# A change to a kernel

A Trainium2 kernel in Tile. Each change is traced through the code before it is run; then its result is given, and at the end why.

## The inputs

From the reference program:

~~~python
D_MODEL = 1024
BATCH = 1
SEQ = 256
DEPTH = 4
N_MIXERS = 3
PLE_DIM = 256
D_FF = 4 * D_MODEL
EPS = 1e-6
NEG_INF = -1e30
S5_GROUP = 16
S5_GROUPS = D_MODEL // S5_GROUP
S5_STATE = 64
S5_CHUNK = 128
FOX_HEADS = 16
FOX_HEAD_DIM = D_MODEL // FOX_HEADS
FOX_IN = 3 * D_MODEL + FOX_HEADS
Q_BLOCK = 128
GLA_HEADS = 4
GLA_KD = D_MODEL // 2
GLA_VD = D_MODEL
GLA_DK = GLA_KD // GLA_HEADS
GLA_DV = GLA_VD // GLA_HEADS
GLA_RANK = 16
GLA_GATE_NORM = 16.0
GLA_CHUNK = 64
GLA_IN = 2 * GLA_KD + 2 * GLA_VD + GLA_RANK
N_A = (DEPTH + 2) // 3
N_B = (DEPTH + 1) // 3
N_C = DEPTH // 3
kernel_name = "hybrid_s5_fox_gla_trunk"
_drawn_inputs = setup_inputs
def setup_inputs(seed: int = 0) -> dict:
    key = jax.random.key(seed)
    ks = iter(jax.random.split(key, 40))
    f32 = jnp.float32
    def nrm(shape, scale):
        return jax.random.normal(next(ks), shape, f32) * scale
    def gain(shape):
        return 1.0 + nrm(shape, 0.02)
    D = D_MODEL
    inputs = {}
    inputs['x'] = nrm((BATCH, SEQ, D), 1.0)
    inputs['p'] = nrm((DEPTH, BATCH, SEQ, PLE_DIM), 1.0)
    inputs['norm_mix'] = gain((DEPTH, D))
    inputs['norm_mlp'] = gain((DEPTH, D))
    inputs['norm_ple'] = gain((DEPTH, D))
    inputs['s5_w_in'] = nrm((N_A, D, D), D ** -0.5)
    inputs['s5_lam_re'] = -0.5 + nrm((N_A, S5_GROUPS, S5_STATE), 0.01)
    inputs['s5_lam_im'] = (math.pi * jnp.arange(S5_STATE, dtype=f32))[None, None, :] + nrm((N_A, S5_GROUPS, S5_STATE), 0.01)
    inputs['s5_log_dt'] = jax.random.uniform(next(ks), (N_A, S5_GROUPS), f32, minval=math.log(1e-3), maxval=math.log(1e-1))
    inputs['s5_b_re'] = nrm((N_A, S5_GROUPS, S5_STATE, S5_GROUP), (2 * S5_GROUP) ** -0.5)
    inputs['s5_b_im'] = nrm((N_A, S5_GROUPS, S5_STATE, S5_GROUP), (2 * S5_GROUP) ** -0.5)
    inputs['s5_c_re'] = nrm((N_A, S5_GROUPS, S5_GROUP, S5_STATE), (S5_STATE) ** -0.5)
    inputs['s5_c_im'] = nrm((N_A, S5_GROUPS, S5_GROUP, S5_STATE), (S5_STATE) ** -0.5)
    inputs['s5_d'] = nrm((N_A, D), 1.0)
    inputs['s5_w_glu'] = nrm((N_A, D, 2 * D), D ** -0.5)
    inputs['s5_w_out'] = nrm((N_A, D, D), D ** -0.5)
    inputs['fox_w_in'] = nrm((N_B, D, FOX_IN), D ** -0.5)
    inputs['fox_b_f'] = jax.random.uniform(next(ks), (N_B, FOX_HEADS), f32, minval=1.0, maxval=5.0)
    inputs['fox_w_out'] = nrm((N_B, D, D), D ** -0.5)
    inputs['gla_w_in'] = nrm((N_C, D, GLA_IN), D ** -0.5)
    inputs['gla_w_g2'] = nrm((N_C, GLA_RANK, GLA_KD), GLA_RANK ** -0.5)
    inputs['gla_b_g'] = nrm((N_C, GLA_KD), 0.1)
    inputs['gla_norm'] = gain((N_C, GLA_VD))
    inputs['gla_w_out'] = nrm((N_C, GLA_VD, D), GLA_VD ** -0.5)
    inputs['mlp_w1'] = nrm((DEPTH, D, D_FF), D ** -0.5)
    inputs['mlp_w2'] = nrm((DEPTH, D_FF, D), D_FF ** -0.5)
    inputs['ple_proj'] = nrm((DEPTH, PLE_DIM, D), PLE_DIM ** -0.5)
    inputs['ple_gate'] = nrm((DEPTH, D, D), D ** -0.5)
    inputs['final_norm'] = gain((D,))
    return inputs
def setup_inputs(seed=0):
    import zlib
    import numpy as np
    out = dict(_drawn_inputs(seed))
    spreads = {}
    factors = {'norm_mix': 3.358,
     'norm_ple': 8.0,
     's5_lam_re': 8.0,
     'gla_b_g': 4.121,
     'gla_norm': 8.0,
     'final_norm': 2.745}
    for name, (base, spread) in spreads.items():
        noise = np.random.default_rng([zlib.crc32(name.encode()), seed]).standard_normal(out[name].shape)
        drawn = base * np.exp(spread * noise) if base else spread * noise
        out[name] = __import__('jax').numpy.asarray(drawn.astype(out[name].dtype))
    for name, factor in factors.items():
        out[name] = (out[name] * factor).astype(out[name].dtype)
    return out
~~~

## The kernel

This version passes the check below. Parts that the changes do not touch are left out, as marked.

~~~python
# ... lines 1 to 5 stand in the diff
from concourse.masks import make_identity
from concourse._compat import with_exitstack
F32 = mybir.dt.float32
F32R = mybir.dt.float32r
BF16 = mybir.dt.bfloat16
AF = mybir.ActivationFunctionType
ALU = mybir.AluOpType
AX = mybir.AxisListType
PSUM = bass.MemoryType.PSUM
# ... lines 15 to 25 stand in the diff
    left, parts = 2.0 * math.pi, []
    for bits in (12, 12, 24):
        m, e = math.frexp(left)
        c = math.ldexp(round(m * 2 ** bits), e - bits)
        parts.append(float(np.float32(c)))
        left -= parts[-1]
    return parts
TURN = _turn()
def drain(steps):
    while True:
        try:
            next(steps)
        except StopIteration as e:
            return e.value
class Trunk:
    def __init__(self, ctx, tc, A):
        self.tc, self.nc, self.A = tc, tc.nc, A
# ... lines 43 to 45 left out
        self.wp = pool("wp", bufs=4)
        self.sc = pool("sc", bufs=2)
        self.dram = pool("dram", bufs=1, space=bass.MemoryType.DRAM)
        self.sm = pool("sm", bufs=4)
        self.pp = pool("pp", bufs=4, space=PSUM)
        self.kept = self.ahead = self.last_unit = None
        self.lo_after = []
        self.pp_done = {}
        P = 128
        const = lambda name, shape, dt=F32: self.const.tile(shape, dt, name=name)
        self.lam = self.s5_load(0)
        self.gains = const("gains", [P, 3 * DEPTH + 1, 8])
        nc.sync.dma_start(self.gains, A["gains"])
        self.HH = [const(f"h{k}", [P, 2, T]) for k in range(4)]
        self.H = [self.HH[k // 2][:, k % 2] for k in range(8)]
        for k in range(4):
            nc.sync.dma_start(self.HH[k], A["xT"][k * 256:(k + 1) * 256, :].rearrange("(k p) t -> p k t", p=P))
        self.ident = const("ident", [P, P])
        make_identity(nc, self.ident)
        self.mhalf = const("mhalf", [P, 1])
        nc.gpsimd.memset(self.mhalf, -0.5)
        self.mean = const("mean", [P, 1])
        nc.gpsimd.memset(self.mean, 1.0 / D)
        self.ones = const("ones", [P, P])
        nc.gpsimd.memset(self.ones, 1.0)
        self.blk = const("blk", [P, 2])
# ... lines 72 to 78 stand in the diff
        nc.gpsimd.memset(self.zero, 0.0)
        self.halfpi = const("halfpi", [P, 1])
# ... lines 81 to 95 stand in the diff
    def t2(self, name, shape=(128, 512), dt=F32, tag="s2"):
        return self.sc.tile(list(shape), dt, name=name, tag=tag, bufs=BUFS[tag])
    def a2(self, name, shape=(128, 512), dt=F32):
        return self.t2(name, shape, dt, "a2")
    def g2(self, name, shape=(128, 512), dt=F32):
        return self.t2(name, shape, dt, "g2")
    def f2(self, name, shape=(128, 2, T), dt=F32):
        return self.t2(name, shape, dt, "s2")
    def t4(self, name, shape=(128, 1024), dt=F32, tag="m4"):
        return self.sc.tile(list(shape), dt, name=name, tag=tag, bufs=BUFS[tag])
    def small(self, name, shape, dt=F32, bufs=2):
        return self.sm.tile(list(shape), dt, name=name, bufs=bufs)
    def psum(self, shape=(128, 512), tag="wk"):
        return self.pp.tile(list(shape), F32, name=tag, tag=tag, bufs=BUFS[tag])
    def ktiles(self, name, n=8, tag="x4"):
        return [self.t4(name, (128, 2, 2, T), F32R, tag) for _ in range(n // 2)]
    def unit(self, src, nk, nc_, scale=None):
        nc = self.nc
        raw = self.wp.tile([128, nk, nc_], F32, name="raw", tag="raw", bufs=BUFS["raw"])
        self.last_unit = nc.sync.dma_start(raw, src.rearrange("(k p) n -> p k n", p=128))
        hi = self.wp.tile([128, nk, nc_], F32R, name="whi", tag="wh", bufs=BUFS["wh"])
        lo = self.wp.tile([128, nk, nc_], F32R, name="wlo", tag="wl", bufs=BUFS["wl"])
# ... lines 118 to 125 left out
    def units(self, w, nk, cb, scale=None):
        for k in range(0, nk, UK):
            yield k, self.unit(w[k * 128:(k + UK) * 128, cb * 512:(cb + 1) * 512], UK, 512, scale)
    def col(self, ps, x, hi, lo, first, last):
        mm = self.nc.tensor.matmul
        mm(ps, hi, x[:, 0], start=first, stop=False, skip_group_check=True)
        mm(ps, hi, x[:, 1], start=False, stop=False, skip_group_check=True)
        self.last_mm = mm(ps, lo, x[:, 0], start=False, stop=last, skip_group_check=True)
    def dense(self, x, w, evac, cbs=(0, 1), scale=None, mid=None, tags=("acc", "acc")):
        nk = 2 * len(x)
        i = 0
        for cb in cbs:
            ps = [self.psum((128, 2, T), tags[cb % 2]) for _ in range(2)]
            for k0, (hi, lo) in self.units(w, nk, cb, scale):
                self.pairs(ps, x, hi, lo, k0, k0 == 0, k0 + UK == nk)
                if mid and i in mid:
                    mid[i]()
                i += 1
            for n in range(2):
                evac(cb * 2 + n, ps[n])
    def pairs(self, ps, x, hi, lo, k, first, last):
        for n in range(4):
            s = slice(n * 128, (n + 1) * 128)
            for i in range(UK):
                self.col(ps[n // 2][:, n % 2], x[(k + i) // 2][:, (k + i) % 2], hi[:, i, s], lo[:, i, s], first and i == n % 2 == 0,
                         last and i == UK - 1)
# ... lines 152 to 160 left out
    def banks(self, tags):
        return [self.psum((128, 2, T), t) for t in tags]
# ... lines 163 to 167 left out
    def rows(self, x, w, cb, evac):
        mm = self.nc.tensor.matmul
        nk = 2 * len(x)
        ps = [self.psum(tag="acc") for _ in range(2)]
        for k0, (hi, lo) in self.units(w, nk, cb):
            for half in range(2):
                t = slice(half * 128, (half + 1) * 128)
                for k in range(UK):
                    a = x[(k0 + k) // 2][:, (k0 + k) % 2]
                    mm(ps[half], a[:, 0, t], hi[:, k], start=k0 + k == 0, stop=False)
                    mm(ps[half], a[:, 0, t], lo[:, k], start=False, stop=False)
# ... lines 179 to 206 stand in the diff
    def split_T(self, src, dst, half, tag="wk"):
        ps = self.psum((128, 4, 128), tag)
        for j in range(4):
            self.nc.tensor.transpose(ps[:, j, :], src[:, j * 128:(j + 1) * 128], self.ident)
        t = slice(half * 128, (half + 1) * 128)
        for j in range(2):
            self.split(ps[:, 2 * j:2 * j + 2], dst[j][:, :, 0, t], dst[j][:, :, 1, t])
# ... lines 214 to 218 left out
    def out_proj(self, x, w):
        def evac(n, ps):
            self.nc.vector.tensor_tensor(self.HH[n], self.HH[n], ps, ALU.add)
        self.dense(x, w, evac, tags=("acc", "wk"))
# ... lines 223 to 230 left out
    def squares(self):
        nc = self.nc
        acc = None
        for k in range(4):
            sq = self.f2("sq")
            nc.scalar.activation(sq, self.HH[k], AF.Square)
            if k:
                nc.vector.tensor_tensor(acc, acc, sq, ALU.add)
            else:
# ... lines 240 to 252 stand in the diff
            if k % 2 == 0:
                sq = self.f2("sq")
                nc.scalar.activation(sq, self.HH[k // 2], AF.Square)
# ... lines 256 to 262 stand in the diff
        nc.vector.tensor_scalar(r, ps, EPS, None, ALU.add)
        if power == -1:
            nc.vector.reciprocal(r, r)
        else:
            nc.gpsimd.tensor_tensor(r, r, self.mhalf.broadcast_to([128, 2]), ALU.pow)
        return r
    def rstd(self, rows):
        nc = self.nc
        ps = self.psum((128, T))
        diag = self.t2("diag", (128, 2, 128))
        for half in range(2):
            nc.vector.tensor_scalar(diag[:, half], self.ident, rows[:, half:half + 1], None, ALU.mult)
        nc.tensor.matmul(ps, self.ones, diag.rearrange("p h t -> p (h t)"), start=True, stop=True)
        r = self.small("rstd", (128, T))
        nc.scalar.copy(r, ps)
        return r
    def scaled(self, row):
        nc = self.nc
        x = self.ktiles("x")
        for k in range(8):
            g = self.gains[:, row, k:k + 1]
            hi, lo = (x[k // 2][:, k % 2, i] for i in range(2))
            nc.scalar.activation(hi, self.H[k], AF.Identity, scale=g)
            nc.vector.scalar_tensor_tensor(lo, self.H[k], g, hi.bitcast(F32), ALU.mult, ALU.subtract)
        return x
    def mlp(self, l):
        nc, A = self.nc, self.A
        x = self.scaled(DEPTH + l)
        sq = self.squares()
        s = {}
        y = r2 = None
        def first(c):
# ... lines 295 to 302 left out
        def second(c, cb):
# ... lines 304 to 307 left out
            for k, (hi, lo) in self.units(A["mlp_w2"][l][c * 512:(c + 1) * 512], 4, cb):
                first, last = c % 4 == k == 0, c % 4 == 3 and k == 2
# ... lines 310 to 324 left out
        for i, step in enumerate(MLP.split()):
            c = int(step[1])
            if step[0] == "f":
                first(c)
                if c == 1:
                    rows = self.rstd_rows(sq, -1)
                if c == 2:
                    r2 = self.rstd(rows)
# ... lines 333 to 336 left out
    def ple_proj(self, l):
        nc, A = self.nc, self.A
        raw = self.a2("praw", (128, 2, T))
        self.load(raw, A["pT"][l].rearrange("(k p) t -> p k t", p=128))
        x = self.ktiles("p", 2, "c4")
        self.split(raw, x[0][:, :, 0], x[0][:, :, 1])
        out = [self.t4("pp", (128, 2, 2, T)) for _ in range(2)]
        self.dense(x, A["ple_proj"][l], lambda n, ps: nc.scalar.copy(out[n // 2][:, n % 2], ps))
        return [out[n // 2][:, n % 2] for n in range(4)]
    def plain_ple_proj(self, l):
# ... lines 347 to 366 stand in the diff
        x = self.scaled(2 * DEPTH + l)
        sq = self.squares()
        v = {}
        def rows():
            v["rows"] = self.rstd_rows(sq)
        def rstd():
            v["r"] = self.rstd(v["rows"])
        def gate(n, ps):
            z = self.t2("z", (128, 2, T))
            for i in (slice(0, 1), slice(1, 2)) if l == DEPTH - 1 and n > 1 else (slice(0, 2),):
                nc.vector.tensor_tensor(z[:, i], ps[:, i], v["r"].unsqueeze(1).broadcast_to([128, i.stop - i.start, T]), ALU.mult)
                nc.scalar.activation(z[:, i], z[:, i], AF.Sigmoid)
                nc.vector.tensor_tensor(z[:, i], z[:, i], pp[n][:, i], ALU.mult)
                nc.vector.tensor_tensor(self.HH[n][:, i], self.HH[n][:, i], z[:, i], ALU.add)
        self.dense(x, A["ple_gate"][l], gate, mid={1: rows, 2: rstd}, tags=("acc", "wk"))
    def side(self, x, w, out):
        nc = self.nc
        raw = self.t2("sraw", (128, 8, 16))
# ... lines 385 to 387 left out
        ps = self.psum((16, T))
        for k in range(8):
            self.col(ps, x[k // 2][:, k % 2], hl[:, 0, k], hl[:, 1, k], k == 0, k == 7)
        nc.scalar.copy(out, ps)
        return out
    def fox(self, l):
        nc, A = self.nc, self.A
        NH, HD = 16, 64
        x = self.scaled(l)
        sq = self.squares()
        bf = self.small("bf", [NH, 1], bufs=1)
# ... lines 399 to 404 stand in the diff
        nc.vector.tensor_scalar(f, f, bf, None, ALU.add)
        self.log_sigmoid((f, e))
        cf = self.a2("cf", (NH, 2, T))
        nc.gpsimd.memset(e, 1.0)
        nc.vector.tensor_tensor_scan(cf[:, 0], e, f, 0.0, ALU.mult, ALU.add)
        nc.vector.tensor_scalar(cf[:, 1], cf[:, 0], -1.0, None, ALU.mult)
        qk = [[self.t4("aug", (128, 2, 2, T)) for _ in range(4)] for i in range(2)]
# ... lines 412 to 448 left out
        for cb in range(2):
# ... lines 450 to 464 left out
    def gla(self, l):
        nc, A = self.nc, self.A
        NH, DK, DV = 4, 128, 256
        x = self.scaled(l)
        sq = self.squares()
# ... lines 470 to 475 left out
        rows = self.rstd_rows(sq)
# ... lines 477 to 491 left out
        last = chunks(cum)[:, :, :, 63:64]
        kd = self.small("kd", [128, NH, 4, 1])
        nc.scalar.activation(kd, last, AF.Exp, scale=1.0 / 16.0)
        e1, e2, e3 = (self.t4(n, (128, NH, T)) for n in ("e1", "e2", "e3"))
# ... lines 496 to 526 left out
        for half in range(2):
# ... lines 528 to 537 left out
        for half in range(2):
            at = att[half]
            for b in range(2):
# ... lines 541 to 565 left out
                for hh in range(2):
                    junk = self.sc.tile([128, DV], BF16, name="junk", tag="junk", bufs=1)
# ... lines 568 to 575 left out
        for b in range(2):
            def gate(half, ps):
                nc.scalar.activation(sr[:, half], ps, AF.Silu, scale=rows[:, half:half + 1])
# ... lines 579 to 584 left out
    def two(self, dst, a, b, c, d, op, tmp):
        V = self.nc.vector
# ... lines 587 to 593 left out
    def s5_scalars(self, j, late=False):
        nc = self.nc
        V = nc.vector
        lam = self.lam if self.lam is not None else self.s5_load(j)
        self.lam = None
        lr, li, ld = (lam[:, i, :] for i in range(3))
# ... lines 600 to 612 stand in the diff
        V.tensor_scalar(k, k, magic, None, ALU.subtract)
        for c in TURN:
            V.tensor_scalar(t, k, c, None, ALU.mult)
            tt(th, th, t, ALU.subtract)
        sh, ch, sn, cs = new("sh"), new("ch"), new("sn"), new("cs")
        yield
        nc.scalar.activation(sh, th, AF.Sin, scale=0.5)
        V.tensor_scalar(t, th, -1.0, None, ALU.mult)
        yield
        tt(t, t, th, ALU.min)
        nc.scalar.activation(ch, t, AF.Sin, scale=0.5, bias=self.halfpi)
# ... lines 624 to 628 left out
        F = self.small("powers", [128, 2, 4, 32], bufs=1)
# ... lines 630 to 632 left out
        def cmul(dst, x, y, *shape):
            dims = "abc"[:len(shape)]
            tmp = [prod[:, i, :math.prod(shape)].rearrange(f"x ({' '.join(dims)}) -> x {' '.join(dims)}", **dict(zip(dims[1:], shape[1:]))) for i in range(2)]
            self.two(dst[0], x[0], y[0], x[1], y[1], ALU.subtract, tmp[0])
            self.two(dst[1], x[0], y[1], x[1], y[0], ALU.add, tmp[1])
        power = lambda m: (F[:, 0, 3 - m, :], F[:, 1, 3 - m, :])
        are, aim = power(1)
        tt(are, mag, cs, ALU.mult)
        tt(aim, mag, sn, ALU.mult)
        cmul(power(2), power(1), power(1), 32)
# ... lines 643 to 649 stand in the diff
        tt(den, den, t, ALU.add)
        nc.vector.reciprocal(den, den)
        V.tensor_scalar(nr, are, -1.0, None, ALU.add)
        G = self.small("cpow", [128, 4, 2, 5, 8], bufs=1)
        blocks = lambda x: x.rearrange("x (b p) -> x b p", b=4)
        g = lambda m: (G[:, :, 0, m, :], G[:, :, 1, m, :])
        gs = lambda a, b: tuple(G[:, :, i, a:b, :].rearrange("x b m p -> x m b p") for i in range(2))
# ... lines 657 to 661 left out
        a1, a2 = (tuple(blocks(x) for x in power(m)) for m in (1, 2))
        cmul(g(1), g(0), a1, 4, 8)
        yield
        cmul(gs(2, 4), gs(0, 2), tuple(x.unsqueeze(1).broadcast_to([128, 2, 4, 8]) for x in a2), 2, 4, 8)
# ... lines 666 to 668 left out
        F8 = by_pair.rearrange("x p i k -> x i p k")
        ri = lambda f: (f[:, 0], f[:, 1]) if f is F1 else (f[:, 1], f[:, 0])
        c2, s2 = new("c2"), new("s2x")
# ... lines 672 to 681 left out
        at = lambda f, a, b: tuple(x[:, :, a:b] for x in ri(f))
# ... lines 683 to 690 left out
        yield
        cmul(at(F8, 2, 3), at(F8, 1, 2), at(F8, 1, 2), 32, 1)
        cmul(at(F8, 3, 5), at(F8, 1, 3), rep(F8, 2, 2), 32, 2)
        yield
        cmul(at(F8, 5, 8), at(F8, 1, 4), rep(F8, 4, 3), 32, 3)
        r4 = new("r4")
        tt(r4, mag, mag, ALU.mult)
# ... lines 698 to 726 stand in the diff
        if not ahead:
            w = [self.wp.tile([128, 2, 8, 64], F32, name=n, tag=n, bufs=BUFS[n]) for n in ("wh", "wl")]
            f = [t.rearrange("x i p n -> x i (p n)") for t in w]
            nc.vector.tensor_tensor(f[0], bT, cf[:, 0:1].broadcast_to([128, 2, 512]), ALU.mult)
            nc.vector.tensor_tensor(f[1][:, 0], bT[:, 0], cf[:, 1], ALU.mult)
            nc.vector.scalar_tensor_tensor(f[1][:, 1], bT[:, 1], -1.0, cf[:, 1], ALU.mult, ALU.mult)
            return [[w[0][:, 0], w[1][:, 1]], [w[1][:, 0], w[0][:, 1]]]
        win = self.t4("win", (128, 2, 8, 64), tag="c4")
# ... lines 735 to 741 left out
    def s5_rot(self, q, b, ahead=False):
        nc = self.nc
        ps = slice(b * 8, b * 8 + 8)
        rot = self.t4("rot", (128, 8, 2, 64), tag="c4" if ahead else "m4")
        other = self.scratch((8, 2, 64))
        F1 = [q["F1"][:, i, ps, :].unsqueeze(2).broadcast_to([128, 8, 16, 8]) for i in range(2)]
        F8 = q["F8"][:, ps].rearrange("x p i a -> x p (i a)").unsqueeze(3).broadcast_to([128, 8, 16, 8])
# ... lines 749 to 756 left out
    def s5_way_out(self, q, b, bc, ahead=False):
        nc = self.nc
        ps = slice(b * 8, b * 8 + 8)
        Q = self.sc.tile([128, 2, 5, 8, 16], F32, name="qo", tag="qo", bufs=BUFS["qo"])
        other = self.scratch((2, 5, 8, 16))
        pw = q["cpow"][:, b].rearrange("x i m p -> x (i m) p").unsqueeze(3).broadcast_to([128, 10, 8, 16])
        for i, t in enumerate((Q, other)):
            nc.vector.tensor_tensor(t.rearrange("x i m p c -> x (i m) p c"), bc[:, 2 + i].unsqueeze(1).broadcast_to([128, 10, 8, 16]), pw, ALU.mult)
        yield
        f, g = (t.rearrange("x i m p c -> x i (m p c)") for t in (Q, other))
        nc.vector.tensor_tensor(f[:, 0], f[:, 0], g[:, 1], ALU.subtract)
        nc.vector.tensor_tensor(f[:, 1], f[:, 1], g[:, 0], ALU.add)
# ... lines 769 to 775 stand in the diff
        dd = q["d"][:, ps]
        return out, qo, bx, dd
    def s5_inside(self, b, out, qo, bx, dd, ahead=False):
        nc = self.nc
        pk = self.psum((32, 8, 4, 16), "mk")
        nc.tensor.matmul(pk, self.zero[:, 0:32], self.zero, start=True, stop=False, skip_group_check=True)
        for p in range(8):
            for i in range(2):
                nc.tensor.matmul(pk[:, p], bx[:, i, p].rearrange("x g c -> x (g c)"), qo[i][:, 0:4, p, :],
                                 start=False, stop=False, skip_group_check=True)
        nc.tensor.matmul(pk[:, :, 0, :], self.ident[0:32, 0:32], dd, start=False, stop=True, skip_group_check=True)
        kk = self.t2("kk", (32, 8, 4, 16))
        nc.scalar.copy(kk, pk)
        return out, self.keep(b, 3, kk, ahead) if ahead else self.s5_lags(b, kk.rearrange("x p l c -> x p (l c)"), nc.scalar)
    def s5_lags(self, b, kk, queue):
        tm = self.tms[b % len(self.tms)]
        v = tm.rearrange("(x s) p i c -> x s p (i c)", s=4)
        for s in range(4):
            queue.dma_start(v[:, s, :, s * 16:64], kk[:, :, 0:64 - 16 * s])
        return tm
# ... lines 796 to 800 left out
    def keep(self, b, i, t, ahead, at=0):
        if ahead:
            f = self.flat(t)
            self.nc.gpsimd.dma_start(self.kept[0][b, i, 0:f.shape[0], at:at + f.shape[1]], f)
        return t
    def s5_inputs(self, u):
        U = self.t2("U", (128, 8, 64))
        for p in range(8):
# ... lines 809 to 827 stand in the diff
            V.tensor_tensor(t, px.unsqueeze(2).broadcast_to([128, 8, 2, 64]), rot, ALU.mult)
        V.tensor_tensor(R[:, 0], X[:, :, 1], Y[:, :, 0], ALU.add)
        V.tensor_tensor(R[:, 1], X[:, :, 0], Y[:, :, 1], ALU.subtract)
# ... lines 831 to 853 stand in the diff
                for g in range(2):
                    nc.tensor.matmul(py[gs[g], p, :], x[gs[g], p, :], w[gs[g], :, p] if w is not tm else w[gs[g], p], start=start and p == 0,
                                     stop=stop and p == 7, skip_group_check=True)
        add(U, tm, start=True)
        parts = [(t[n], out[i]) for n in range(len(terms[0])) for i, t in enumerate(terms)]
        for n, (t, w) in enumerate(parts):
# ... lines 860 to 876 stand in the diff
        for b in range(4):
            bT, cf, bc = made
            yield
            yield from self.s5_rot(q, b, ahead=True)
            yield
            if parts:
                self.s5_inside(b - 1, *parts, ahead=True)
            yield from self.s5_in(b, bT, cf, ahead=True)
            yield
            parts = yield from self.s5_way_out(q, b, bc, ahead=True)
            if b < 3:
                made = self.s5_fetch(j, q, b + 1)
        yield
        yield
# ... lines 891 to 906 stand in the diff
            nc.sync.dma_start(f, self.kept[0][b, i, :, :f.shape[1]])
# ... lines 908 to 979 stand in the diff
        for k in range(8):
            nc.gpsimd.tensor_scalar(gain[:, k], self.ident, self.gains[:, 3 * DEPTH, k:k + 1], None, ALU.mult)
        ms = self.psum((128, 2))
        hT = [[self.psum((128, 4, 128), tag) for tag in tags] for tags in (("acc", "acc"), ("po", "mk"))]
        sq = [self.t4("sq", (128, 4, T), tag="c4") for _ in range(2)]
        halves = [slice(half * 128, (half + 1) * 128) for half in range(2)]
# ... lines 986 to 988 left out
        for k in range(8):
            s = sq[k // 4][:, k % 4]
            nc.scalar.activation(s, self.H[k], AF.Square)
            for half, t in enumerate(halves):
                last = nc.tensor.matmul(ms[:, half:half + 1], s[:, t], self.mean, start=k == half == 0, stop=k == 7, skip_group_check=True)
# ... lines 994 to 999 left out
        for half in range(2):
# ... lines 1001 to 1009 left out
def trunk_kernel(ctx, tc, A, out, plan=None):
# ... lines 1011 to 1028 left out
    gains = np.concatenate([a["norm_mix"], a["norm_mlp"], a["norm_ple"], a["final_norm"][None]])
# ... lines 1030 to 1046 left out
    bT = lambda v: np.broadcast_to(v.reshape(n, 4, 8, 2, 64, 16).transpose(0, 1, 3, 5, 2, 4)[:, :, :, :, None], (n, 4, 2, 16, 4, 8, 64)).reshape(n, 4, 128, 512)
# ... lines 1048 to 1055 left out
    A = {k: nc.dram_tensor(k, v.shape, mybir.dt.from_np(v.dtype), kind="ExternalInput").ap() for k, v in arrays.items()}
# ... lines 1057 to 1061 left out
~~~

## The check

Each version is built for the chip and then run in the instruction-level simulator with its race detector on. The run must end, and the outputs must be finite and agree with the reference within bounds. A version can fail by a data race, a semaphore race, a deadlock, NaN or inf, wrong values, a read of memory that it has not written, or a refusal by the build. The simulator fills memory that was never written with NaN and refuses most reads of bytes that still belong to an earlier tile. Tile gives a tile its slot at its first write; tiles of one tag take their slots in the order in which the code first writes them, while other ready work may be reordered; a deadlock over slots is found when the kernel is built. The race detector takes semaphore waits and drains, with what follows from them, as order. Queue order serves between TensorE's matmuls and transposes, except in the row-tile case below; on another engine it does not order a compute instruction's write after an earlier compute instruction's read, whatever the distance. It also counts as data races, when nothing orders them, two engines on one PSUM bank and 32-partition quadrant, reads included; two matmuls from different row tiles of one tiling mode into one bank and quadrant; and two Pool instructions in which different Q7 cores both read or both write the same 16 partitions, the cores being counted from each operand's start partition. A wait on an engine's compute instruction covers its earlier compute instructions. Most reads of SBUF or PSUM bytes last written under another tensor's name are refused, padding included.

## Change 1, to the kernel above

~~~diff
--- before.py
+++ after.py
@@ -1,5 +1,5 @@
 import math
-from contextlib import nullcontext
+from contextlib import contextmanager, nullcontext
 import concourse.bass as bass
 import concourse.tile as tile
 from concourse import mybir
@@ -15,11 +15,12 @@
 T, D, FF, DEPTH = 256, 1024, 4096, 4
 EPS = 1e-6
 UK = 2
-BUFS = {"raw": 3, "wh": 4, "wl": 4, "x4": 4, "m4": 6, "win": 1, "c4": 6, "qo": 2, "tm": 3, "s2": 10, "a2": 4, "wt": 4, "g2": 3,
+BUFS = {"raw": 3, "wh": 4, "wl": 4, "x4": 4, "m4": 6, "win": 1, "c4": 6, "qo": 2, "tm": 3, "s2": 10, "a2": 4, "wt": 4, "g2": 2, "bx": 1,
         "acc": 3, "wk": 3, "po": 1, "mk": 1}
-FIRST = "f0 w0 o0 w1 i0 w2 w3 f1 s0 i1 o1 s1 p0 f2 i2 y0 o2 s2 y1 f3 i3 o3 s3"
-LATER = "w0 i0 o0 w1 i1 o1 w2 s0 i2 w3 s1 p3 y0 o2 s2 i3 y1 o3 s3"
-HELD = 2
+FIRST = """n0 w0 z0 w1 z1 w2 w3 f1 u0 w4 w5 r0 i0 x0 o0 f2 u1 w6 k0 s0 w7 e0 r1 i1 f3 y0 t0 p0 x1 o1 g0 u2 p1 k1 l0 s1 a0 p2 e1 r2 i2 y1 t1 p3 x2 o2 g1 u3
+k2 l1 l2 s2 b0 a1 e2 y2 l3 r3 i3 t2 b1 x3 o3 g2 k3 l4 l5 s3 a2 b2 e3 l6 y3 t3 g3 a3 l7 b3"""
+LATER = """h0 h1 c0 w0 h2 n0 w1 h3 z0 f0 q0 w2 h4 z1 w3 h5 u0 w4 h6 w5 u1 h7 l0 x0 w6 s0 f1 q1 w7 u2 e0 l1 x1 p0 y0 u3 s1 t0 p1 g0 a0 e1 f2 q2 l2 x2 b0 y1 s2 t1 p2 g1 a1 l3
+e2 f3 q3 x3 p3 y2 b1 s3 t2 g2 l4 a2 l5 e3 b2 l6 y3 t3 g3 a3 l7 b3"""
 MLP = "f0 f1 f2 s00 f3 s10 s20 s30 s01 s11 f4 s21 f5 s31 s40 f6 f7 s50 s60 s70 s41 s51 s61 s71"
 def _turn():
     import numpy as np
@@ -72,7 +73,7 @@
         nc.gpsimd.affine_select(self.blk[:, 0:1], self.ones[:, :1], [[0, 1]], ALU.is_ge, 0.0, base=63, channel_multiplier=-1)
         nc.gpsimd.affine_select(self.blk[:, 1:2], self.ones[:, :1], [[0, 1]], ALU.is_ge, 0.0, base=-64, channel_multiplier=1)
         self.nblk = const("nblk", [P, 2])
-        nc.gpsimd.tensor_scalar(self.nblk, self.blk, -1.0, None, ALU.mult)
+        nc.scalar.mul(self.nblk, self.blk, -1.0)
         self.eye16 = const("eye16", [32, 16])
         nc.vector.tensor_tensor(self.eye16, self.ident[0:32, 0:16], self.ident[0:32, 16:32], ALU.add)
         self.zero = const("zero", [1, 512], BF16)
@@ -81,15 +82,27 @@
         nc.gpsimd.memset(self.halfpi, math.pi / 2)
         self.tms = [const(f"tm{i}", [P, 8, 4, 16]) for i in range(3)]
         for t in self.tms:
-            nc.gpsimd.memset(t, 0.0)
+            nc.vector.memset(t, 0.0)
+    @contextmanager
+    def in_order(self, *engines):
+        traced = self.nc.cur_bb.bb.instructions
+        before = traced[-1]
+        yield
+        start = next(k for k in reversed(range(len(traced))) if traced[k] is before) + 1
+        for e in engines:
+            last = None
+            for i in [i for i in traced[start:] if i.engine == e]:
+                if last is not None:
+                    self.tc.add_manual_dep(i, last.name, mybir.DependencyInfo(mybir.DependencyClass.NoSync, mybir.DependencyReason.DATA), reason="in_order")
+                last = i
     def masks(self):
         nc, P = self.nc, 128
         const = lambda name, shape, dt=F32: self.const.tile(shape, dt, name=name)
         self.far = const("far", [P, T])
-        nc.gpsimd.memset(self.far, 0.0)
+        self.tc.keep_in_program_order(nc.gpsimd.memset(self.far, 0.0))
         nc.gpsimd.affine_select(self.far, self.far, [[-1, T]], ALU.is_ge, 1e30, base=128, channel_multiplier=1)
         self.causal = const("causal", [P, 4, 64], mybir.dt.int8)
-        nc.gpsimd.memset(self.causal, 1)
+        self.tc.keep_in_program_order(nc.gpsimd.memset(self.causal, 1))
         for c in range(2):
             v = self.causal[c * 64:(c + 1) * 64]
             nc.gpsimd.affine_select(v, v, [[0, 4], [1, 64]], ALU.is_ge, 0, base=0, channel_multiplier=-1)
@@ -179,28 +192,12 @@
                     mm(ps[half], a[:, 1, t], hi[:, k], start=False, stop=k0 + k == nk - 1)
         for half in range(2):
             evac(half, ps[half])
-    def block(self, x, w, b):
-        ps = self.psum((128, 2, T), "acc")
-        for k0 in (0, 4):
-            hi, lo = self.unit(w[k0 * 128:(k0 + 4) * 128, b * 256:(b + 1) * 256], 4, 256)
-            for n in range(2):
-                c = slice(n * 128, (n + 1) * 128)
-                for k in range(4):
-                    self.col(ps[:, n], x[(k0 + k) // 2][:, k % 2], hi[:, k, c], lo[:, k, c], k0 + k == n == 0, k0 + k == 7)
-        return ps
-    def plain_block(self, x, w, b, hold=None):
-        nc = self.nc
-        ps = self.psum((128, 2, T), "acc")
-        for i in range(2):
-            tag = ("raw", "wh", "wl")[(2 * b + i) % 3]
-            raw = self.wp.tile([128, 4, 256], F32, name=tag, tag=tag, bufs=BUFS[tag])
-            self.last_unit = nc.sync.dma_start(raw, w[i * 512:(i + 1) * 512, b * 256:(b + 1) * 256].rearrange("(k p) n -> p k n", p=128))
-            with self.tc.issue_after(hold.ins) if hold and b + i >= HELD else nullcontext():
-                for n in range(2):
-                    for k in range(4):
-                        nc.tensor.matmul(ps[:, n], raw[:, k, n * 128:(n + 1) * 128], x[4 * i + k], start=i == k == n == 0, stop=i == 1 and k == 3,
-                                         skip_group_check=True)
-        return ps
+    def half(self, x, w, i):
+        b, i = i // 2, i % 2
+        tag = ("raw", "wh", "wl")[(2 * b + i) % 3]
+        raw = self.wp.tile([128, 4, 256], F32, name=tag, tag=tag, bufs=BUFS[tag])
+        self.last_unit = self.nc.sync.dma_start(raw, w[i * 512:(i + 1) * 512, b * 256:(b + 1) * 256].rearrange("(k p) n -> p k n", p=128))
+        return raw
     def split(self, src, hi, lo):
         self.nc.scalar.copy(hi, src)
         self.nc.vector.tensor_tensor(lo, src, hi.bitcast(F32), ALU.subtract)
@@ -240,13 +237,14 @@
                 acc = sq
         return acc
     def rstd_rows(self, sq, power=-0.5):
-        nc = self.nc
+        return self.inverse_root(self.mean_squares(sq), power)
+    def mean_squares(self, sq):
         ps = self.psum((128, 2))
         for half in range(2):
             for k in range(2):
-                nc.tensor.matmul(ps[:, half:half + 1], sq[:, k, half * 128:(half + 1) * 128], self.mean, start=k == 0, stop=k == 1)
-        return self.inverse_root(ps, power)
-    def rstd_summed(self):
+                self.nc.tensor.matmul(ps[:, half:half + 1], sq[:, k, half * 128:(half + 1) * 128], self.mean, start=k == 0, stop=k == 1)
+        return ps
+    def summed_squares(self):
         nc = self.nc
         ps = self.psum((128, 2))
         for k in range(8):
@@ -256,7 +254,7 @@
             for half in range(2):
                 nc.tensor.matmul(ps[:, half:half + 1], sq[:, k % 2, half * 128:(half + 1) * 128], self.mean, start=k == half == 0, stop=k == 7,
                                  skip_group_check=True)
-        return self.inverse_root(ps)
+        return ps
     def inverse_root(self, ps, power=-0.5):
         nc = self.nc
         r = self.small("rrow", [128, 2], bufs=4)
@@ -347,20 +345,20 @@
         nc, A = self.nc, self.A
         x = self.a2("praw", (128, 2, T))
         self.load(x, A["pT"][l].rearrange("(k p) t -> p k t", p=128))
-        out = []
+        out = self.pp_done[l] = []
         for cb in range(2):
             raw = self.wp.tile([128, UK, 512], F32, name="raw", tag="raw", bufs=BUFS["raw"])
             self.last_unit = nc.sync.dma_start(raw, A["ple_proj"][l][:, cb * 512:(cb + 1) * 512].rearrange("(k p) n -> p k n", p=128))
             t = self.t4("pp", (128, 2, 2, T))
             for i in range(2):
-                ps = self.psum((128, 2, T), "acc")
+                ps = self.psum((128, 2, T), "po")
                 for n in range(2):
                     for k in range(2):
                         c = (2 * i + n) * 128
                         nc.tensor.matmul(ps[:, n], raw[:, k, c:c + 128], x[:, k], start=k == 0, stop=k == 1)
                 nc.scalar.copy(t[:, i], ps)
-            out += [t[:, 0], t[:, 1]]
-        return out
+                out.append(t[:, i])
+                yield
     def ple(self, l):
         nc, A = self.nc, self.A
         pp = self.pp_done.pop(l, None) or self.ple_proj(l)
@@ -399,6 +397,7 @@
         self.load(bf, A["fox_bf"])
         f, e = (self.small(n, (NH, T), bufs=1) for n in ("w1", "w2"))
         rows = self.rstd_rows(sq)
+        self.masks()
         r = self.rstd(rows)
         self.side(x, A["fox_wf"], f)
         nc.vector.tensor_tensor(f, f, r[0:NH], ALU.mult)
@@ -600,13 +599,16 @@
         sd = self.small("sd", [32, 32], bufs=1)
         nc.sync.dma_start(sd, self.A["s5_dT"][j])
         d = self.small("dd", [32, 32, 16], bufs=1)
-        nc.gpsimd.tensor_tensor(d, self.eye16.unsqueeze(1).broadcast_to([32, 32, 16]), sd.unsqueeze(2).broadcast_to([32, 32, 16]), ALU.mult)
+        V.tensor_tensor(d, self.eye16.unsqueeze(1).broadcast_to([32, 32, 16]), sd.unsqueeze(2).broadcast_to([32, 32, 16]), ALU.mult)
         new = lambda name: self.small(name, [128, 32], bufs=1)
         tt = V.tensor_tensor
         dt, mag, th, k, t = new("dt"), new("mag"), new("th"), new("turns"), new("tmp")
         nc.scalar.activation(dt, ld, AF.Exp)
         tt(mag, lr, dt, ALU.mult)
         nc.scalar.activation(mag, mag, AF.Exp)
+        if not late:
+            junk = self.small("junk1", [128, 1], bufs=1)
+            self.tc.keep_in_program_order(nc.scalar.activation(junk, self.halfpi, AF.Sin))
         tt(th, li, dt, ALU.mult)
         magic = 1.5 * 2.0 ** 23
         V.tensor_scalar(k, th, 1.0 / (2.0 * math.pi), magic, ALU.mult, ALU.add)
@@ -643,7 +645,7 @@
         cmul(power(3), power(2), power(1), 32)
         yield
         if not late:
-            tab, mark = self.s5_table(j, F)
+            tab = self.s5_table(j, F)
         den, nr, cre, cim = new("den"), new("nr"), new("cre"), new("cim")
         tt(den, lr, lr, ALU.mult)
         tt(t, li, li, ALU.mult)
@@ -698,29 +700,30 @@
         tt(r4, r4, r4, ALU.mult)
         q = dict(cpow=G, powers=F, r4=r4, F1=F1, F8=by_pair, d=d)
         if not late:
-            q.update(tab=tab, mark=mark)
+            q.update(tab=tab)
         return q
     def s5_table(self, j, F):
         nc = self.nc
         ps = self.psum((128, 2, 128), "mk")
         nc.tensor.matmul(ps.rearrange("p i x -> p (i x)"), self.zero[:, 0:128], self.zero[:, 0:256], start=True, stop=True)
         for i in range(2):
-            mark = nc.tensor.transpose(ps[:, i, :], F[:, i].rearrange("x s p -> x (s p)"), self.ident)
+            nc.tensor.transpose(ps[:, i, :], F[:, i].rearrange("x s p -> x (s p)"), self.ident)
         ct = self.a2("ct", (128, 2, 2, 64))
         nc.scalar.copy(ct.rearrange("x i g n -> x i (g n)"), ps)
         tab = self.dram.tile([2, 4, 4, 2, 8, 64], F32, name=f"tab{j}")
         for i in range(2):
             for g in range(2):
-                nc.gpsimd.dma_start(tab[g, :, :, i].rearrange("s b p n -> (s b) p n"), ct[:, i, g, :])
-        return tab, mark
+                self.last_tab = nc.gpsimd.dma_start(tab[g, :, :, i].rearrange("s b p n -> (s b) p n"), ct[:, i, g, :])
+        return tab
     def s5_fetch(self, j, q, b):
         nc = self.nc
+        bc = self.g2("bc", (128, 4, 8, 16))
+        nc.gpsimd.dma_start(bc, self.A["s5_bc"][j, :, b])
         bT, cf = (self.t4(n, (128, 2, 512), tag="wt") for n in ("bT", "coef"))
-        nc.gpsimd.dma_start(bT, self.A["s5_bT"][j, b])
+        with self.tc.issue_after(self.last_tab.ins):
+            nc.gpsimd.dma_start(bT, self.A["s5_bT"][j, b])
         for g in range(2):
             nc.gpsimd.dma_start(cf[g * 64:(g + 1) * 64], q["tab"][g, :, b].rearrange("s i p n -> s (i p n)").unsqueeze(0).broadcast_to([16, 4, 1024]))
-        bc = self.g2("bc", (128, 4, 8, 16))
-        nc.gpsimd.dma_start(bc, self.A["s5_bc"][j, :, b])
         return bT, cf, bc
     def s5_in(self, b, bT, cf, ahead=False):
         nc = self.nc
@@ -769,7 +772,7 @@
         qo = [Q[:, i] for i in range(2)]
         out = [self.keep(b, 2, qo[i][:, 1:5], ahead, i * 512) for i in range(2)]
         yield
-        bx = self.g2("bx", (128, 2, 8, 2, 16))
+        bx = self.t2("bx", (128, 2, 8, 2, 16), tag="bx")
         for g in range(2):
             nc.scalar.activation(bx[:, 0, :, g, :], bc[:, 0], AF.Identity, scale=self.blk[:, g:g + 1])
             nc.scalar.activation(bx[:, 1, :, g, :], bc[:, 1], AF.Identity, scale=self.nblk[:, g:g + 1])
@@ -809,19 +812,19 @@
             queue = self.nc.scalar if p % 2 else self.nc.sync
             queue.dma_start(U[:, p], u[p % 4 * 32:p % 4 * 32 + 32, p // 4].rearrange("x (s j) -> x s j", s=4))
         return U
-    def s5_states(self, b, U, win, rot, d0, split):
-        nc = self.nc
-        V = nc.vector
+    def s5_way_in(self, U, win):
         xs = []
         for ri in range(2):
-            px = self.psum((128, 8, 64), "acc" if b % 2 else "wk")
+            px = self.psum((128, 8, 64))
             for p in range(8):
                 for i, w in enumerate(win[ri]):
                     for g in range(2):
                         r = slice(g * 64, (g + 1) * 64)
-                        nc.tensor.matmul(px[r, p, :], w[r, p], U[r, p, :], start=i == 0, stop=i == len(win[ri]) - 1, skip_group_check=True)
+                        self.nc.tensor.matmul(px[r, p, :], w[r, p], U[r, p, :], start=i == 0, stop=i == len(win[ri]) - 1, skip_group_check=True)
             xs.append(px)
-        s, c = rot[:, :, 0], rot[:, :, 1]
+        return xs
+    def s5_states(self, xs, rot, d0):
+        V = self.nc.vector
         R, P, W = (self.t4(n, (128, 2, 8, 64), tag="c4") for n in ("R", "P", "W"))
         X, Y = (t.rearrange("x i p j -> x (i p j)").rearrange("x (p i j) -> x p i j", p=8, i=2) for t in (P, W))
         for t, px in zip((X, Y), xs):
@@ -831,23 +834,26 @@
         flat = lambda t: t.rearrange("x p j -> x (p j)")
         for i in range(2):
             V.tensor_tensor_scan(flat(R[:, i]), flat(d0), flat(R[:, i]), 0.0, ALU.mult, ALU.add)
+        return R, P, W
+    def s5_turned(self, R, P, W, rot, split):
+        V = self.nc.vector
+        s, c = rot[:, :, 0], rot[:, :, 1]
         V.memset(P[:, :, :, 0:1], 0.0)
         r, c, s = R[:, :, :, 0:63], c[:, :, 0:63], s[:, :, 0:63]
         V.tensor_tensor(P[:, :, :, 1:64], r, c.unsqueeze(1).broadcast_to([128, 2, 8, 63]), ALU.mult)
         if split:
             V.memset(W[:, :, :, 0:1], 0.0)
             V.tensor_tensor(W[:, 0, :, 1:64], r[:, 1], s, ALU.mult)
-            last = V.scalar_tensor_tensor(W[:, 1, :, 1:64], r[:, 0], -1.0, s, ALU.mult, ALU.mult)
-            self.lo_after.append(last)
-            return U, [[P[:, i], W[:, i]] for i in range(2)]
+            V.scalar_tensor_tensor(W[:, 1, :, 1:64], r[:, 0], -1.0, s, ALU.mult, ALU.mult)
+            return [[P[:, i], W[:, i]] for i in range(2)]
         w = W[:, :, :, 1:64]
         V.tensor_tensor(w, r, s.unsqueeze(1).broadcast_to([128, 2, 8, 63]), ALU.mult)
         V.tensor_tensor(P[:, 0, :, 1:64], P[:, 0, :, 1:64], w[:, 1], ALU.add)
         V.tensor_tensor(P[:, 1, :, 1:64], P[:, 1, :, 1:64], w[:, 0], ALU.subtract)
-        return U, [[P[:, 0]], [P[:, 1]]]
-    def s5_outputs(self, b, U, terms, out, tm, gT):
-        nc = self.nc
-        py = self.psum((128, 8, 64), "po")
+        return [[P[:, 0]], [P[:, 1]]]
+    def s5_outputs(self, U, terms, out, tm):
+        nc = self.nc
+        py = self.psum((128, 8, 64), "mk")
         gs = [slice(g * 64, (g + 1) * 64) for g in range(2)]
         def add(x, w, start=False, stop=False):
             for p in range(8):
@@ -860,17 +866,20 @@
             add(t, w, stop=n == len(parts) - 1)
         G = self.t2("G", (128, 4, 8, 16))
         nc.scalar.activation(G, py.rearrange("x p (i c) -> x i p c", i=4), AF.Gelu_apprx_tanh)
-        pg = self.psum((128, 2, T), "acc")
+        return G
+    def s5_turn_over(self, G, hi):
+        pg = self.psum((128, 2, T), "po")
         for i in range(4):
-            nc.tensor.transpose(pg[:, :, i::4], G[:, i].rearrange("x p c -> x (p c)"), self.ident)
-        self.split(pg, gT[b][:, :, 0], gT[b][:, :, 1])
+            self.nc.tensor.transpose(pg[:, :, i::4], G[:, i].rearrange("x p c -> x (p c)"), self.ident)
+        self.nc.scalar.copy(hi, pg)
+        return pg
     def s5_ahead(self, l):
         j = l // 3
         q = yield from self.s5_scalars(j, late=True)
         self.kept = self.dram.tile([4, 4, 128, 1024], F32, name="kept"), q["r4"]
         yield
         yield
-        q["tab"], _ = self.s5_table(j, q["powers"])
+        q["tab"] = self.s5_table(j, q["powers"])
         made = self.s5_fetch(j, q, 0)
         yield
         parts = None
@@ -891,16 +900,27 @@
         self.s5_inside(3, *parts, ahead=True)
     def s5(self, l):
         nc, A = self.nc, self.A
+        with self.in_order(mybir.EngineType.PE, mybir.EngineType.DVE):
+            gT, last = self.s5_steps(l)
+        m = self.ktiles("glu", tag="m4")
+        self.lo_after = [last]
+        for b, sg in enumerate(self.sg):
+            def left(n, ps):
+                t = sg[n % 2]
+                nc.vector.tensor_tensor(t, ps, t, ALU.mult)
+                self.split(t, m[n][:, :, 0], m[n][:, :, 1])
+            self.dense(gT, A["s5_w_glu"][l // 3], left, (b,), tags=("acc", "wk"))
+        self.lo_after = []
+        self.out_proj(m, A["s5_w_out"][l // 3])
+    def s5_steps(self, l):
+        nc, A = self.nc, self.A
         j = l // 3
         first = self.kept is None
-        us = []
-        def w_in(b):
-            w = A["s5_w_in"][j]
-            ps = self.plain_block(x, w, b, q["mark"]) if first else self.block(x, w, b)
-            u = self.t2("u", (128, 2, 4, 64))
-            nc.vector.tensor_tensor(u.rearrange("x k s j -> x k j s"), ps.rearrange("x k (j s) -> x k j s", s=4),
-                                    r.rearrange("x (j s) -> x j s", s=4).unsqueeze(1).broadcast_to([128, 2, 64, 4]), ALU.mult)
-            us.append(self.s5_inputs(u.rearrange("x k s j -> x k (s j)")))
+        w_in, w_glu = A["s5_w_in"][j], A["s5_w_glu"][j]
+        v = {}
+        us, parts, rots, ins, outs, xs, states, Gs, units = ({} for _ in range(9))
+        gT = []
+        q = {}
         def fetch(b, i, shape, tag):
             t = self.t4("kept", shape, tag=tag)
             f = self.flat(t)
@@ -908,72 +928,112 @@
             return t
         def decay(b):
             d0 = self.t2("decay", (128, 8, 64))
-            nc.scalar.copy(d0, r4[:, b * 8:(b + 1) * 8].unsqueeze(2).broadcast_to([128, 8, 64]))
+            nc.scalar.copy(d0, (q["r4"] if first else self.kept[1])[:, b * 8:(b + 1) * 8].unsqueeze(2).broadcast_to([128, 8, 64]))
             nc.vector.memset(d0[:, :, 0:1], 0.0)
             return d0
-        def make_in(b):
-            d0 = decay(b)
+        def h(i):
+            units["h", i] = self.unit(w_in[i % 2 * 512:(i % 2 + 1) * 512, i // 2 * 256:(i // 2 + 1) * 256], 4, 256)
+        def w(i):
+            b, i = i // 2, i % 2
+            if i == 0:
+                us[b] = self.psum((128, 2, T), "acc")
+            ps = us[b]
             if first:
-                rot = drain(self.s5_rot(q, b))
-                return drain(self.s5_in(b, *parts[b][0:2])), rot, d0
-            win = fetch(b, 0, (128, 2, 8, 64), "win")
-            return [[win[:, i]] for i in range(2)], fetch(b, 1, (128, 8, 2, 64), "m4"), d0
-        def make_out(b):
+                raw = self.half(x, w_in, 2 * b + i)
+            else:
+                hi, lo = units.pop(("h", 2 * b + i))
+            for n in range(2):
+                c = slice(n * 128, (n + 1) * 128)
+                for k in range(4):
+                    if first:
+                        nc.tensor.matmul(ps[:, n], raw[:, k, c], x[4 * i + k], start=i == k == n == 0, stop=i == 1 and k == 3, skip_group_check=True)
+                    else:
+                        self.col(ps[:, n], v["x"][2 * i + k // 2][:, k % 2], hi[:, k, c], lo[:, k, c], i == k == n == 0, i == 1 and k == 3)
+        def u(b):
+            t = self.t2("u", (128, 2, 4, 64))
+            nc.vector.tensor_tensor(t.rearrange("x k s j -> x k j s"), us[b].rearrange("x k (j s) -> x k j s", s=4),
+                                    v["r"].rearrange("x (j s) -> x j s", s=4).unsqueeze(1).broadcast_to([128, 2, 64, 4]), ALU.mult)
+            us[b] = self.s5_inputs(t.rearrange("x k s j -> x k (s j)"))
+        def c(_):
+            v["x"] = self.scaled(l)
+            v["sq"] = self.squares()
+        def n(_):
+            v["ms"] = self.summed_squares() if first else self.mean_squares(v["sq"])
+        def z(i):
             if first:
-                return self.s5_inside(b, *drain(self.s5_way_out(q, b, parts[b][2])))
-            out = fetch(b, 2, (128, 2, 4, 8, 16), "m4")
-            return [out[:, i] for i in range(2)], self.s5_lags(b, self.kept[0][b, 3, 0:32, 0:512].rearrange("x (p f) -> x p f", p=8), nc.sync)
+                if i == 0:
+                    v["scalars"] = self.s5_scalars(j)
+                    for _ in range(4):
+                        next(v["scalars"])
+                    v["rows"] = self.inverse_root(v["ms"])
+                    for _ in range(3):
+                        next(v["scalars"])
+                    return
+                v["r"] = self.rstd(v["rows"])
+                q.update(drain(v["scalars"]))
+                f(0)
+            elif i == 0:
+                v["rows"] = self.inverse_root(v["ms"])
+            else:
+                v["r"] = self.rstd(v["rows"])
+        def f(b):
+            if first:
+                parts[b] = self.s5_fetch(j, q, b)
+            else:
+                win = fetch(b, 0, (128, 2, 8, 64), "win")
+                ins[b] = [[win[:, i]] for i in range(2)]
+                rots[b] = fetch(b, 1, (128, 8, 2, 64), "m4"), decay(b)
+        def q_(b):
+            t = fetch(b, 2, (128, 2, 4, 8, 16), "m4")
+            outs[b] = [t[:, i] for i in range(2)], self.s5_lags(b, self.kept[0][b, 3, 0:32, 0:512].rearrange("x (p f) -> x p f", p=8), nc.sync)
+        def r(b):
+            rots[b] = drain(self.s5_rot(q, b)), decay(b)
+        def i(b):
+            ins[b] = drain(self.s5_in(b, *parts[b][0:2]))
+        def o(b):
+            outs[b] = drain(self.s5_way_out(q, b, parts[b][2]))
+        def k(b):
+            outs[b] = self.s5_inside(b, *outs[b])
+        def x_(b):
+            xs[b] = self.s5_way_in(us[b], ins[b])
+        def s(b):
+            states[b] = self.s5_states(xs[b], *rots[b])
+        def e(b):
+            states[b] = self.s5_turned(*states[b], rots[b][0], first)
+        def y(b):
+            Gs[b] = self.s5_outputs(us[b], states[b], *outs[b])
+        def t(b):
+            gT.extend([] if gT else self.ktiles("g"))
+            Gs[b] = self.s5_turn_over(Gs[b], gT[b][:, :, 0])
+        def g(b):
+            hi, lo = gT[b][:, :, 0], gT[b][:, :, 1]
+            v["last"] = nc.vector.tensor_tensor(lo, Gs[b], hi.bitcast(F32), ALU.subtract)
+        def p(_):
+            if "p" not in v:
+                v["p"] = self.plain_ple_proj(l)
+            next(v["p"])
+        def ahead(i):
+            units[i % 2, i // 2] = self.unit(w_glu[i // 2 * 256:(i // 2 + 1) * 256, (2 + i % 2) * 512:(3 + i % 2) * 512], UK, 512)
+        def gate(cb, b):
+            if b == 0:
+                v[cb] = self.banks(("acc", "wk") if cb else ("acc", "acc"))
+            self.pairs(v[cb], gT, *units.pop((cb, b)), 2 * b, b == 0, b == 3)
+            if b == 3:
+                sg = [self.f2("sg") for _ in range(2)]
+                for d, ps in zip(sg, v[cb]):
+                    nc.scalar.activation(d, ps, AF.Sigmoid)
+                self.sg.append(sg)
+        self.sg = []
         if first:
-            r = self.rstd(self.rstd_summed())
             x = [self.t4("x", (128, 4, T), tag="x4") for _ in range(2)]
             x = [x[k // 4][:, k % 4] for k in range(8)]
-            for k in range(8):
-                nc.scalar.activation(x[k], self.H[k], AF.Identity, scale=self.gains[:, l, k:k + 1])
-            q = drain(self.s5_scalars(j))
-            r4 = q["r4"]
-        else:
-            x = self.scaled(l)
-            r4 = self.kept[1]
-            r = self.rstd(self.rstd_rows(self.squares()))
-        ins, outs, states, gT = [], [], [], []
-        parts = {}
-        def step(what, b):
-            if what == "w":
-                w_in(b)
-            elif what == "f":
-                parts[b] = self.s5_fetch(j, q, b)
-            elif what == "i":
-                ins.append(make_in(b))
-            elif what == "o":
-                outs.append(make_out(b))
-            elif what == "s":
-                states.append(self.s5_states(b, us[b], *ins[b], first))
-            elif what == "p":
-                self.pp_done[l] = self.plain_ple_proj(l) if first else self.ple_proj(l)
-            elif what == "y":
-                gT.extend([] if gT else self.ktiles("g"))
-                self.s5_outputs(b, *states[b], *outs[b], gT)
-        for t in (FIRST if first else LATER).split():
-            step(t[0], int(t[1]))
-        m = self.ktiles("glu", tag="m4")
-        for b in range(2):
-            sg = [None, None]
-            def right(n, ps):
-                sg[n % 2] = self.f2("sg")
-                nc.scalar.activation(sg[n % 2], ps, AF.Sigmoid)
-            def left(n, ps):
-                t = sg[n % 2]
-                nc.vector.tensor_tensor(t, ps, t, ALU.mult)
-                self.split(t, m[n][:, :, 0], m[n][:, :, 1])
-            rest = {i: lambda i=i: self.s5_outputs(2 + i, *states[2 + i], *outs[2 + i], gT) for i in range(2)}
-            rest[2] = lambda: self.lo_after.pop(0) if self.lo_after else None
-            self.lo_after = self.lo_after[-2:]
-            self.dense(gT, A["s5_w_glu"][j], right, (b + 2,), mid=None if b else rest, tags=("acc", "acc") if b else ("wk", "wk"))
-            self.dense(gT, A["s5_w_glu"][j], left, (b,))
-        self.lo_after = []
-        if first:
-            self.masks()
-        self.out_proj(m, A["s5_w_out"][j])
+            for kk in range(8):
+                nc.scalar.activation(x[kk], self.H[kk], AF.Identity, scale=self.gains[:, l, kk:kk + 1])
+        steps = dict(h=h, w=w, u=u, c=c, n=n, z=z, f=f, q=q_, r=r, i=i, o=o, k=k, x=x_, s=s, e=e, y=y, t=t, g=g, p=p, l=ahead, a=lambda b: gate(0, b),
+                     b=lambda b: gate(1, b))
+        for step in (FIRST if first else LATER).split():
+            steps[step[0]](int(step[1]))
+        return gT, v["last"]
     def final(self, out):
         nc = self.nc
         gain = self.t4("gain", (128, 8, 128))
~~~

### Trace

1. Hunks in order.
 - Imports: `contextmanager`. `BUFS`: "g2" 3→2, new "bx": 1. `HELD` removed, and `FIRST`/`LATER` become long step lists.
 - `nblk` goes to ScalarE and the `tms` memsets to VectorE. New `in_order`. The masks' memsets get `keep_in_program_order`.
 - `block` and `plain_block` are replaced by `half`. `mean_squares` is taken out of `rstd_rows`, and `rstd_summed` becomes `summed_squares`, which returns `ps`.
 - `plain_ple_proj` becomes a generator with PSUM tag "po". `masks()` moves into `fox`.
 - `s5_scalars`: `d` goes to VectorE, a junk Sin is added, the mark is dropped. `s5_fetch` loads `bc` first, and `bT` comes after `last_tab`.
 - `bx` has its own tag. `s5_states` is split in three, `py` moves to "mk" and `pg` to "po".
 - `s5` runs `s5_steps` inside `in_order`; the sigmoid half of the GLU is accumulated within the steps.

2. Space. `bc` is 4·8·16·4 = 2048 B and `bx` is 2·8·2·16·4 = 2048 B. Three g2 slots were 6 KiB; two plus one bx are 6 KiB. `junk1` is tiny, so there is no growth of note. PSUM stays at acc 3 + wk 3 + po 1 + mk 1 = 8 banks.

3. Operands. `nc.scalar.mul(self.nblk, self.blk, -1.0)`, `V.tensor_tensor(d, ...)` and `nc.vector.memset(t, 0.0)` are SBUF to SBUF and legal. `halfpi` is memset before the junk Sin reads it, and junk is never read. `nc.scalar.copy(hi, pg)` reads PSUM, which ScalarE may do.

4. Do step names shadow each other? `w` rebinds `i`, `n`, `c`, `k` locally. `q` is the dict while `q_` is the step. `range(9)` matches nine names. The loop `for kk` spares `k`. `s5_states` no longer needs `s, c`; `s5_turned` defines them. `outs[b]` is a 4-tuple for `k`, then `(out, tm)` for `y`. The names hold.

5. Are the lists complete? FIRST has w0–w7, f1–f3 (f0 inside z1), r, i, x, o, k, s, e, y, t, g for 0–3, p four times, l0–l7, a0–a3 and b0–b3. LATER has h0–h7, each before its w. `ahead(i)` stores `(i%2, i//2)`: a1 needs l2, b1 needs l3, a3 needs l6. In both lists each l precedes its use and each g precedes its a. The four `next(v["p"])` meet four yields, so `pp_done[l]` holds four entries.

6. `z(0)` calls next seven times on `s5_scalars`. Six yields are printed and several stretches are left out; the total cannot be formed from the page. Nothing printed shows it to be short.

7. Now acc with 3 slots. FIRST: us0, us1, us2 at w0, w2, w4; us3 at w6 takes us0's slot, since u0 precedes w4. a0 needs two: u1 and u2 come before it. b0 needs one: u3 comes before it. LATER: w6 follows u0 and u1; a0 follows u3. No PE instruction waits here on a DVE instruction placed behind it.

8. wk with 3 slots. x0 takes two, released at s0; x1 follows s0, x2 follows s1. FIRST: s2 precedes b0 (one slot), then x3 takes two. LATER: x2 holds two, b0 takes the third, s2 frees two, x3 takes them. Both fit exactly.

9. po with one slot is where forced order can bite. FIRST has `t0 p0 x1 o1 g0`: p0's matmul waits until `pg` is read by g0's DVE subtract, and DVE order puts o1 ahead of g0. Does o1's DVE work need p0 or x1? It reads bc1 and cpow and writes Q; qo has two slots and o0 uses only one. Its DVE lines read no PSUM, so g0 runs, then p0, then x1. The tag of `scratch` is left out: if it shared "m4" with p0's `t`, first-write order would close a cycle. Its printed call of 2·5·8·16·4 = 5 KiB exceeds the 4 KiB m4 tile shapes, which does not suggest that tag.

10. Second po crossing: `t1 p3 x2 o2 g1`. p3 reuses the pp tile begun at p2; Q2 takes Q0's slot, free after y0. LATER's `t0 p1 g0` and `t1 p2 g1` have no DVE work between. mk runs k0, y0, k1, y1, k2, y2, k3, y3, each evacuated by ScalarE, after the table's copy.

11. SBUF tags. bc3 (f3) waits for bc1's release at o1, which needs nothing from f3. wt: f2 follows i0, f3 follows i1. bx: o1 follows k0, o2 follows k1. x4: gT's four tiles come after w7, the last use of x.
 m4: FIRST has one rot live plus two pp, then 2 + 4 glu = 6. LATER peaks near five. win: f1 follows x0, f2 follows x1. wh: at i3 the live ones are l3 and i3, so 4 suffice; LATER holds h6, h7, l0 at once, also enough.

12. PSUM accumulation of the gates stays open over many steps. `first and i == n % 2 == 0` starts once per bank; the second half of the bank meets clear bits and overwrites. By the Trainium skill a start clears only its own bank and quadrants, and x, y, t and p use other banks. The groups survive.

13. Races. `g` reads `pg` and `hi`; `hi` is written by the ScalarE copy that also reads `pg`, so the two reads of the bank are ordered by the data. `tms[0]` is rewritten at k3 after y0, a tracked dependency. NoSync edges add queue order; the data dependencies come from tile accesses. `masks` now runs in `fox` before its use, and layers 1 and 2 are its users.

14. Values. Sigmoid of column blocks 2 and 3 is stored in `self.sg` in order cb 0, 1, since a3 precedes b3; `left` multiplies by `sg[n % 2]`, the same pairing as before. Layer 3's `plain_ple_proj` uses plain F32 matmuls as layer 0 did.

15. Weighing: no certain fault appears. The riskiest new access is p0's write to the single po bank between t0 and g0, closed by `v["last"] = nc.vector.tensor_tensor(lo, Gs[b], ...)` not depending on PE work behind p0. Residual doubts are a slot cycle through the left-out scratch tag and the count of yields. The forecast is that the version passes.

Verdict before the run: it passes the check (chance of passing: 73 in 100).

### Result

The version passed the check.

## Why change 1 passed

A near version deadlocked:

~~~text
DeadlockException: Deadlock detected!
Tile F8_2964 (needed by I-3193, InstMemset from kernel.py::689) is waiting for a slot of tag 'F8' (without tag= or offset=, a tile's tag is its name) of pool 'sm' (bufs=1); all of that tag's slots are held by F8_279.
Tile bc_3556 (needed by I-3557, InstDMACopy from kernel.py::721) is waiting for a slot of tag 'g2' of pool 'sc' (bufs=2); all of that tag's slots are held by bc_493, bc_585.
Tile raw_1253 (needed by I-1254, InstDMACopy from kernel.py::128) is waiting for a slot of tag 'raw' (without tag= or offset=, a tile's tag is its name) of pool 'wp' (bufs=3); all of that tag's slots are held by raw_1094, raw_1100, raw_857.
[cut]
~~~

From that version to this one:

~~~diff
--- before.py
+++ after.py
@@ -352,5 +352,5 @@
             t = self.t4("pp", (128, 2, 2, T))
             for i in range(2):
-                ps = self.psum((128, 2, T), "acc")
+                ps = self.psum((128, 2, T), "po")
                 for n in range(2):
                     for k in range(2):
~~~

The passing version holds because the projection's bank is no longer taken from "acc": `ps = self.psum((128, 2, T), "po")`. Rule (code and check): a tile waits for a free slot of its tag, while `in_order` fixes the order on PE and DVE.

With "acc" (3 slots), `FIRST` runs `a0 p2 e1 r2 i2 y1 t1 p3 x2 o2 g1 u3`. At p2 the first gate holds two slots until a3, and `us[3]`, allocated at w6, holds the third until u3. p2's matmul therefore waits for u3 on DVE. u3 is queued behind g1, g1 reads the bank written by t1, and t1 is queued on PE behind p2. That is a cycle. In `LATER`, a0 and b0 hold all three slots when p2 comes, another cycle (layer 3; read from the code, not shown in the printed message).

The printed message does not name "acc"; its list is cut. The waits on `F8_2964`, `bc_3556` and `raw_1253` are likely downstream.

Within the steps, the only other user of "po" is `pg`. At p0, g0 frees it, and the DVE work before g0 (o1) needs nothing from PE behind p0. p3 waits likewise on g1, behind o2. The order `t1 p3` already has t1 ahead on PE.

On a chip. No chip run of this version is shown, and a pass in the simulator leaves that open.

The trace in hindsight. The forecast was right. Steps 7 and 9 decided it: within the steps acc serves only the `us` tiles and the gates, and the single "po" bank is shared by `pg` and the projection without a DVE-to-PE cycle; step 10 covers p3 in the same way. Step 6 left the yield count open and step 9 the tag of `scratch`, both resting on left-out lines; the result settles that neither stops the build. Step 7 did not say how tight acc is: at p2 in `FIRST` all three slots are held.

To carry over. When instructions on two engines are pinned to written order, list the holders of each PSUM tag at every allocation, and check that the instruction freeing the needed slot does not sit behind one that depends on the allocating engine's later work.
